# A change to a kernel

A Trainium2 kernel in Tile. Each change is traced through the code before it is run; then its result is given, and at the end why.

## The inputs

From the reference program:

~~~python
D_MODEL = 2048
BATCH = 1
SEQ = 512
DEPTH = 1
CTX_LEN = 256
GRID_W = 64
D_MIX = D_MODEL
D_SSD = D_MIX // 2
D_HYENA = D_MIX - D_SSD
SSD_HEAD_DIM = 64
SSD_HEADS = D_SSD // SSD_HEAD_DIM
SSD_GROUPS = 2
SSD_HPG = SSD_HEADS // SSD_GROUPS
SSD_STATE = 128
SSD_CONV = 3
SSD_CHUNK = 128
D_XBC = D_SSD + 2 * SSD_GROUPS * SSD_STATE
HY_SHORT = 3
HY_EMB = 33
HY_BANDS = (HY_EMB - 1) // 2
HY_ORDER = 64
HY_TARGET = 1e-2
HY_FAST_PCT = 0.3
HY_SLOW_PCT = 1.5
D_FF = -(-8 * D_MODEL // (3 * 256)) * 256
N_IN = D_SSD + D_XBC + 2 * SSD_HEADS + 3 * D_HYENA
RMS_EPS = 1e-6
POS_THETA = 10000.0
kernel_name = 'hymba_ssd_hyena_diffusion_block'
~~~

The reference program's inputs, by name, type and shape:

~~~text
x: float32 [1, 512, 2048]
c: float32 [1, 2048]
ctx: float32 [1, 256, 2048]
c_ctx: float32 [2048]
w_ada: float32 [1, 2048, 12288]
b_ada: float32 [1, 12288]
norm_mix_pre: float32 [1, 2048]
norm_mix_post: float32 [1, 2048]
norm_ffn_pre: float32 [1, 2048]
norm_ffn_post: float32 [1, 2048]
w_in: float32 [1, 2048, 5664]
ssd_conv_w: float32 [1, 3, 1536]
ssd_conv_b: float32 [1, 1536]
ssd_a_log: float32 [1, 2, 16]
ssd_dt_bias: float32 [1, 2, 16]
ssd_d: float32 [1, 16]
ssd_norm: float32 [1, 1024]
hy_conv_w: float32 [1, 3, 3072]
hy_conv_b: float32 [1, 3072]
hy_w1: float32 [1, 33, 64]
hy_b1: float32 [1, 64]
hy_w2: float32 [1, 64, 64]
hy_b2: float32 [1, 64]
hy_w3: float32 [1, 64, 64]
hy_b3: float32 [1, 64]
hy_w4: float32 [1, 64, 2048]
hy_freq: float32 [1, 64]
hy_bias: float32 [1, 1024]
w_out: float32 [1, 2048, 2048]
w_gate: float32 [1, 2048, 5632]
w_up: float32 [1, 2048, 5632]
w_down: float32 [1, 5632, 2048]
~~~

## The kernel

This version passes the check below. Parts that the changes do not touch are left out, as marked.

~~~python
from contextlib import ExitStack
import numpy as np
import concourse.bass as bass
import concourse.tile as tile
from concourse import mybir
from concourse._compat import with_exitstack
F32 = mybir.dt.float32
F32R = mybir.dt.float32r
BF16 = mybir.dt.bfloat16
AF = mybir.ActivationFunctionType
ALU = mybir.AluOpType
PSUM = bass.MemoryType.PSUM
DRAM = bass.MemoryType.DRAM
D = 2048
L = 512
LC = 256
KT = D // 128
NFF = 5632
# ... lines 19 to 24 stand in the diff
AX = 3
AH = 2
A0 = 2
AZ = 3
AW = 1
PC = 1.3
PX = 0.65
YC = 1
FG = 2
FP = 2
FQ = (1,)
YF = 5
YT = 2
PS = 1.6
# ... lines 39 to 41 left out
V_ADA = 0
# ... lines 43 to 45 left out
V_FPOST = 144
# ... lines 47 to 52 left out
V_N = 320
LE, GE, GT, LT = 0, 1, 2, 3
@with_exitstack
def block_kernel(ctx: ExitStack, tc: tile.TileContext, I: dict, out: bass.AP, dbg=None, stop=None):
    nc = tc.nc
    dbg = dbg or {}
    def pool(name, bufs=1, side="left", **kw):
        return tc.tile_pool(name=name, bufs=bufs, side=side, **kw)
    def act(o, i, f, bias=0.0, scale=1.0):
        nc.scalar.activation(out=o, in_=i, func=f, bias=bias, scale=scale)
    def stt(o, a, s, b, op0, op1):
        nc.vector.scalar_tensor_tensor(out=o, in0=a, scalar=s, in1=b, op0=op0, op1=op1)
    def tt(e, o, a, b, op):
        e.tensor_tensor(out=o, in0=a, in1=b, op=op)
    def mm(o, lhsT, rhs, start, stop):
        nc.tensor.matmul(o, lhsT, rhs, start=start, stop=stop)
    def dump(name, src):
        if name in dbg:
            nc.sync.dma_start(dbg[name], src)
    MUL, ADD, SUB, MAX, MIN = ALU.mult, ALU.add, ALU.subtract, ALU.max, ALU.min
    cst = ctx.enter_context(pool("cst"))
    big = ctx.enter_context(pool("big"))
    wp = ctx.enter_context(pool("wp"))
    acc_ps = ctx.enter_context(tc.tile_pool(name="acc_ps", bufs=4, space=PSUM))
# ... lines 77 to 83 stand in the diff
        return f"{s}_{uniq[0]}"
    def acc():
        return acc_ps.tile([128, 512], F32, tag="acc", name=nm("acc"))
    def aux():
        return aux_ps.tile([128, 512], F32, tag="aux", name=nm("aux"))
    ident = cst.tile([128, 128], F32, name="ident")
    ones = cst.tile([128, 128], F32, name="ones")
    nhalf = cst.tile([128, 4], F32, name="nhalf")
    vec = cst.tile([128, V_N], F32, name="vec")
    bc = cst.tile([128, 80], F32, name="bc")
    cc = cst.tile([128, KT, 2], F32, name="cc")
    mod = cst.tile([128, 8, 16], F32, name="mod")
    cst.tile([128, 40], F32, name="pad0")
    nc.gpsimd.memset(ones, 1.0)
# ... lines 98 to 105 stand in the diff
    credit = [0.0]
    def pump():
        credit[0] = min(credit[0] + pace[0], 4.0)
        while credit[0] >= 1 and (urgent or fillers):
            q = urgent or fillers
            try:
                next(q[0])
                credit[0] -= 1
            except StopIteration:
                q.pop(0)
    def drain(nxt=()):
        flush(nxt)
        while urgent or fillers:
            for _ in (urgent or fillers).pop(0):
                pass
    def wraw(ap):
        raw = wp.tile([128, 1024], F32, tag="raw", bufs=3, name=nm("raw"))
        n = ap.shape[-1]
        nc.sync.dma_start(raw[:, :n], ap)
        return raw
    def wload(ap, eng=nc.vector):
        raw = wraw(ap)
        n = ap.shape[-1]
        hi = wp.tile([128, 1024], F32R, tag="whi", bufs=3, name=nm("whi"))
        lo = wp.tile([128, 1024], F32R, tag="wlo", bufs=3, name=nm("wlo"))
        nc.scalar.copy(out=hi[:, :n], in_=raw[:, :n])
        tt(eng, lo[:, :n], raw[:, :n], hi[:, :n].bitcast(F32), SUB)
        return [(hi[:, o : min(o + 128, n)], lo[:, o : min(o + 128, n)]) for o in range(0, n, 128)]
    def wload_big(ap, q):
        raw = wraw(ap)
# ... lines 136 to 143 stand in the diff
    def split(hi, lo, src):
        nc.scalar.copy(out=hi, in_=src)
        tt(nc.vector, lo, src, hi.bitcast(F32), SUB)
    def mm3(o, wh, wl, xh, xl, first, last):
        mm(o, wh, xh, first, False)
        mm(o, wh, xl, False, False)
        mm(o, wl, xh, False, last)
    ahead, stash = [], []
    def push(w, body):
        if not isinstance(w, list):
            w = stash.pop(0) if stash else wload(w)
        ahead.append((w, body))
        if len(ahead) > 2:
            w, fn = ahead.pop(0)
            fn(w)
        return ahead[-1][0]
    def flush(nxt=()):
        nxt = list(nxt)
        while ahead or nxt:
            if nxt:
                stash.append(wload(nxt.pop(0)))
            if ahead:
                w, fn = ahead.pop(0)
                fn(w)
    def gemm(src, terms, c0, c1, then):
        n, job = len(terms), {}
        def body(half):
            def run(w):
                if half == 0:
                    job["p"] = acc()
                p = job["p"][:, : c1 - c0]
                for k8 in range(8):
                    k = half * 8 + k8
                    xh, xl = terms[k]
                    mm3(p, *w[k8], xh[:, c0:c1], xl[:, c0:c1], k == 0, k == n - 1)
                    if k8 % 4 == 3:
                        pump()
                if half == n // 8 - 1:
                    then(p)
            return run
        return [push(src[half], body(half)) for half in range(n // 8)]
    def ssq_add(pr, sq, nt, first, last):
        for t in range(nt):
            nc.tensor.matmul(pr[:, t : t + 1], sq[:, t * 128 : (t + 1) * 128], ones[:, 0:1],
                             start=first and t == 0, stop=last and t == nt - 1, skip_group_check=True)
    class Sumsq:
        def __init__(self, nt, acc=None, count=0):
            self.nt, self.n = nt, nt * 128
            self.acc, self.first, self.left, self.last = acc, True, count, []
        def add(self, src):
            self.left -= 1
            if self.first:
                self.first = False
                if self.acc is None:
                    self.acc = rsm.tile([128, 256], F32, tag="gs", bufs=2, name=nm("gs"))
                act(self.acc[:, : self.n], src, AF.Square)
                return
            sq = square(src, self.n)
            if self.left not in (0, 1):
                tt(nc.gpsimd, self.acc[:, : self.n], self.acc[:, : self.n], sq[:, : self.n], ADD)
            else:
                self.last.append(sq)
        def total(self):
            pr = aux()
            parts = [self.acc] + self.last
            for i, p in enumerate(parts):
                ssq_add(pr, p, self.nt, i == 0, i == len(parts) - 1)
            return pr
    def rstd_steps(sums, n, nt, dst):
        pr = sums.total()
        r4 = rsm.tile([128, 4], F32, tag="r4", name=nm("r4"))
        nc.vector.tensor_scalar(out=r4[:, :nt], in0=pr[:, :nt], scalar1=1.0 / n, scalar2=EPS, op0=MUL, op1=ADD)
        tt(nc.gpsimd, r4[:, :nt], r4[:, :nt], nhalf[:, :nt], ALU.pow)
        dg = rsm.tile([128, 4, 128], F32, tag="dg", name=nm("dg"))
        for t in range(nt):
            act(dg[:, t, :], ident, AF.Copy, scale=r4[:, t : t + 1])
# ... lines 220 to 223 left out
        nc.scalar.copy(out=dst, in_=pb[:, : nt * 128])
        yield
    def square(src, n):
        sq = rsm.tile([128, 512], F32, tag="sq", bufs=2, name=nm("sq"))
        act(sq[:, :n], src, AF.Square)
        return sq
    def pos_load(pl, pc_=None):
        pr_ = pl.tile([128, 8, 8], F32, name=nm("posr"))
        if pc_ is None:
            pc_ = pl.tile([128, 8, 64], F32, name=nm("posc"))
        nc.sync.dma_start(pr_, I["posr"])
        nc.sync.dma_start(pc_, I["posc"])
        return pr_, pc_
    def add_pos(eng, pos, o, xin, kt):
        if kt < 8:
            p = pos[0][:, kt, :].unsqueeze(2).broadcast_to([128, 8, 64])
        else:
            p = pos[1][:, kt - 8, :].unsqueeze(1).broadcast_to([128, 8, 64])
        tt(eng, o.rearrange("p (r c) -> p r c", r=8), xin.rearrange("p (r c) -> p r c", r=8), p, ADD)
    def modulated(hi, lo, xin, a, b, r, n):
        t = rsm.tile([128, 512], F32, tag="mt", bufs=2, name=nm("mt"))
        stt(t[:, :n], xin, a, r, MUL, MUL)
        act(hi, t[:, :n], AF.Identity, bias=b)
        stt(lo, t[:, :n], b, hi.bitcast(F32), ADD, SUB)
    def ada_steps(secs):
        for who, sec, slot in secs:
            for g in range(4):
                accv = wp.tile([128, 512], F32, tag="ada", name=nm("ada"))
                for pc in range(8):
                    raw = wraw(I["ada2"][sec - 1, g, pc])
                    for j in range(2):
                        kt = pc * 2 + j
                        w = raw[:, j * 512 : (j + 1) * 512]
# ... lines 257 to 259 left out
                        else:
                            stt(accv, w, cv, accv, MUL, ADD)
# ... lines 262 to 266 left out
                c0 = V_ADA + sec * 16 + g * 4
                tt(nc.vector, mod[:, slot, g * 4 : g * 4 + 4], pm[:, 0:4], vec[:, c0 : c0 + 4], ADD)
                yield
    ada_g = ada_steps([(0, 2, 4), (0, 3, 5), (0, 4, 6), (0, 5, 7)])
    def ada(n):
        for _ in range(n):
            next(ada_g, None)
    st_cm = pool("st", side="right")
    st = st_cm.__enter__()
    crow = st.tile([8, 512], F32, name="crow")
    nc.sync.dma_start(crow, I["crow"])
    nc.sync.dma_start(ident, I["ident"])
    pos = pos_load(st)
    xp = [st.tile([128, 4, 512], F32, name=f"xp{i}") for i in range(4)]
    for i in range(4):
        nc.sync.dma_start(xp[i], I["xT"][:, 4 * i : 4 * i + 4, :])
    nc.sync.dma_start(vec, I["vec"])
    rx = cst.tile([128, 512], F32, name="rx")
    cb = st.tile([128, 2, 2048], F32, name="cb")
    for w in range(2):
        for q in range(4):
            pb = aux()
            i = w * 4 + q
            mm(pb, ident[:8, i : i + 1].broadcast_to([8, 128]), crow, True, True)
            act(cb[:, w, q * 512 : (q + 1) * 512], pb, AF.Silu)
    wst = {}
    def start_gemm(k):
        for n, (wh, wl) in enumerate(wst.pop(k)):
            m = 128 if n < 5 else 32
            mm3(ps_start[n][:m], wh[:, :m], wl[:, :m], hh[k], hl[k], k == 0, k == KT - 1)
    def st_raw(ap):
        raw = st.tile([128, 1024], F32, tag="ada1", bufs=5, name=nm("ada1"))
        nc.sync.dma_start(raw, ap)
        return raw
    def st_wload(k):
        wst[k] = wload(I["w_start"][k], nc.gpsimd)
    axc = st.tile([128, 2, 16], F32, name="axc")
    psc = {}
    def scale_piece(g, pc):
        raw = st_raw(I["ada2"][0, g, pc])
        if pc == 0:
            psc[g] = aux()
        for j in range(2):
            kt = pc * 2 + j
            mm(psc[g][:2, :], cc[:, kt, :], raw[:, j * 512 : (j + 1) * 512], kt == 0, kt == KT - 1)
        if pc == 7:
            row = st.tile([2, 512], F32, tag="row", bufs=1, name=nm("row"))
            nc.scalar.copy(out=row, in_=psc[g][:2, :])
# ... lines 315 to 317 left out
            c0 = V_ADA + 16 + g * 4
            for w in range(2):
                tt(nc.vector, mod[:, 2 * w + 1, g * 4 : g * 4 + 4], pm[:, w : w + 8 : 2], vec[:, c0 : c0 + 4], ADD)
            stt(axc[:, 0, g * 4 : g * 4 + 4], mod[:, 1, g * 4 : g * 4 + 4], 1.0,
                vec[:, V_NPRE + g * 4 : V_NPRE + g * 4 + 4], ADD, MUL)
    def shift_piece(k):
        pt = st.tile([128, 2, 2], F32, tag="pt", bufs=3, name=nm("pt"))
        for half in range(2):
            raw = st_raw(I["ada1"][k, half])
            for w in range(2):
                jk = st.tile([128, 1024], BF16, tag="jk", bufs=1, name=nm("jk"))
                nc.vector.scalar_tensor_tensor(
                    out=jk, in0=raw, scalar=1.0, in1=cb[:, w, half * 1024 : (half + 1) * 1024], op0=MUL, op1=MUL,
                    accum_out=pt[:, w, half : half + 1])
        stt(mod[:, 0:4:2, k], pt[:, :, 0], vec[:, V_ADA + k : V_ADA + k + 1], pt[:, :, 1], ADD, ADD)
    class StartSum:
        def __init__(self):
            self.row, self.acc = aux(), st.tile([128, 512], F32, name="sx")
        def add(self, k, xk):
            if k == NSQ:
                act(self.acc, xk, AF.Square)
# ... lines 339 to 342 left out
            else:
                tt(nc.vector, self.acc, self.acc, sq, ADD)
        def total(self):
            mm(self.row[0:1, :], ones[:, 0:1], self.acc, NSQ == 0, True)
            row = st.tile([2, 512], F32, tag="row", bufs=1, name=nm("row"))
            nc.scalar.copy(out=row[0:1, :], in_=self.row[0:1, :])
# ... lines 349 to 362 left out
    for _ in r_steps:
# ... lines 364 to 434 left out
    def u_out(pv, px, j):
        v = hy1.tile([128, 512], F32, tag="hcv", bufs=3, name=nm("hv"))
        conv(v, pv, 512, V_HW, 24, V_HB, 16 + j)
        x1 = hy1.tile([128, 512], F32, tag="hcv", bufs=3, name=nm("hx1"))
# ... lines 439 to 481 left out
    nc.scalar.copy(out=dtT[:, 0:512], in_=ps_start[5][:32, :])
# ... lines 483 to 495 left out
    def xbc_done(j):
        def run(p):
            xbc_out(p, 512, j, BT[1] if j == 9 else None, place_x)
            ada(AX)
# ... lines 500 to 508 left out
    drain([I["w_dt"][0], I["w_dt"][1]])
# ... lines 510 to 519 left out
        nc.scalar.copy(out=dtT[:, 512:768], in_=p[:32, :])
# ... lines 521 to 537 left out
        act(e, e, AF.Exp, scale=-1.0)
# ... lines 539 to 552 left out
        for _ in range(4):
# ... lines 554 to 564 left out
    def cxbc_done(j):
        def run(p):
            xbc_out(p, 256, j, None, place_c)
# ... lines 568 to 571 left out
    drain([I["w_hy"][21, 0], I["w_hy"][21, 1]])
# ... lines 573 to 580 left out
    def states(td, B, g):
        ps = aux()
# ... lines 583 to 593 left out
    def ctx_states():
        prev = None
        for i in range(2):
            for g in range(2):
                for d in range(2):
# ... lines 599 to 603 left out
                    ps = states(t, Btc[:, c - 4, :], g)
# ... lines 605 to 611 left out
    drain([I["w_hy"][22, 0], I["w_hy"][22, 1]])
# ... lines 613 to 628 left out
    ah = sd.tile([128, 6, 32], F32R, name="ah")
    al = sd.tile([128, 6, 32], F32R, name="al")
# ... lines 631 to 639 left out
    def block_of(g, c, q4):
        ars = []
        for d in range(2):
            hi = of_heads(nc.gpsimd, f"arh{d}", 2 - d, F32R, ah.bitcast(F32), c, d, g, q4)
            lo = of_heads(nc.vector, f"arl{d}", 2 - d, F32R, al.bitcast(F32), c, d, g, q4)
# ... lines 645 to 653 left out
    def ssd():
        for g in range(2):
            seq = [3, 2, 1, 0, 1, 2, 3]
            ahead = []
# ... lines 658 to 664 left out
            for c in (3, 2, 1):
                ps = states(td, Bt[:, c, :], g)
# ... lines 667 to 672 left out
            for c in range(4):
                sl = slice(c * 128, (c + 1) * 128)
# ... lines 675 to 681 left out
                if c == 0:
                    block = block_of(g, 0, 0)
# ... lines 684 to 686 left out
                def diag(E, q4):
                    for r in range(4):
                        q = (q4 * 4 + r) * 64
                        nc.tensor.matmul(yd[:, q : q + 64], E[:, r, :], x[:, q : q + 64],
                                         start=q == 0, stop=q == 448, skip_group_check=True)
                for q4 in range(2):
                    ars, w = block
                    sg = aux()
                    for i, (d, ar) in enumerate(ars):
                        mm(sg, mr[:, d, :], ar, i == 0, i == 3)
                    if q4 == 0 or c < 3:
                        block = block_of(g, c + q4, 1 - q4)
                    E = sd.tile([128, 4, 128], F32, tag="E", bufs=2, name=nm("E"))
                    act(E.rearrange("p a b -> p (a b)"), sg, AF.Exp)
                    tt(nc.vector, E, E, sc.unsqueeze(1).broadcast_to([128, 4, 128]), MUL)
# ... lines 702 to 707 left out
                t1 = sd.tile([128, 512], F32, tag="t1", bufs=2, name=nm("t1"))
                t2 = sd.tile([128, 512], F32, tag="t2", bufs=1, name=nm("t2"))
                if c < 3:
                    td = xdd_of(x, c, 0, g)
                for d, H, t in ((0, Hf, t1), (1, Hb[c], t2)):
                    po = aux()
                    mm(po, CT[g][:, sl], H, True, True)
# ... lines 715 to 721 left out
                if c < 3:
                    ps = states(td, Bt[:, c, :], g)
                    Hn = sd.tile([128, 512], F32, tag="hf", bufs=2, name=nm("hf"))
                    advance(Hn, Hf, ps, c, 0, g)
                    Hf = Hn
                for _ in range(YT):
# ... lines 728 to 732 left out
                nc.scalar.copy(out=yt.rearrange("p a b -> p (a b)"), in_=pt)
                nc.sync.dma_start(ysd[g * 4 : g * 4 + 4, :, sl].rearrange("j p t -> p j t"), yt)
    fillers.append(ssd())
# ... lines 736 to 738 left out
    def x0_done(j):
        def run(p):
            x0 = hy1.tile([128, 512], F32, tag="hcv", bufs=3, name=nm("x0"))
            conv(x0, p, 512, V_HW, 24, V_HB, j)
            nc.sync.dma_start(x0d[j], x0)
            ada(A0)
        return run
    for j in range(8):
        gemm(I["w_hy"][j], hx, 0, 512, x0_done(j))
    drain([I["w_z"][0, 0], I["w_z"][0, 1]])
    for j in range(8):
        dump(f"ysT{j}", ysd[j])
    sd_cm.__exit__(None, None, None)
    hy1_cm.__exit__(None, None, None)
    sg_cm.__exit__(None, None, None)
    sp_cm.__exit__(None, None, None)
# ... lines 755 to 757 left out
    ysp = yst_cm.__enter__()
    ysT = [ysp.tile([128, 512], F32, name=f"ysT{j}") for j in range(8)]
    krd = dram.tile([4, 128, 9, 256], F32, name="krd")
    rn = rsm.tile([128, 8], F32, name="rn")
    fq_cm = pool("fq", side="right")
    fq = fq_cm.__enter__()
# ... lines 764 to 767 left out
    ml_cm = pool("ml", side="right")
    ml = ml_cm.__enter__()
    zp = ml.tile([33, 512], F32, name="zp")
    w1 = ml.tile([33, 64], F32, name="w1")
    w23 = ml.tile([64, 2, 64], F32, name="w23")
    hb = ml.tile([64, 4], F32, name="hb4")
# ... lines 774 to 781 left out
    def mlp():
        hin = zp
        for i in range(3):
            pm = aux()
            mm(pm[:64, :], w1 if i == 0 else w23[:, i - 1, :], hin, True, True)
            ag = ml.tile([64, 512], F32, tag="ag", name=nm("ag"))
            kq = ml.tile([64, 512], F32, tag="kq", name=nm("kq"))
# ... lines 789 to 791 left out
            nc.vector.tensor_scalar(out=kq, in0=kq, scalar1=MAGIC, scalar2=None, op0=SUB)
            for part in (C1, C2, C3):
                stt(ag, kq, -part, ag, MUL, ADD)
            nc.vector.tensor_scalar(out=ag, in0=ag, scalar1=PI, scalar2=-PI, op0=MIN, op1=MAX)
            hn = h3 if i == 2 else ml.tile([64, 512], F32, tag="hn", name=nm("hn"))
# ... lines 797 to 800 left out
    def z_tile(j):
        def run(p):
            sz = rsm.tile([128, 512], F32, tag="mt", bufs=2, name=nm("sz"))
            act(sz, p, AF.Silu)
            tt(nc.vector, ysT[j], ysT[j], sz, MUL)
            gs.add(ysT[j])
            ada(AZ)
        nc.sync.dma_start(ysT[j], ysd[j])
        gemm(I["w_z"][j], hx, 0, 512, run)
    fillers.append(mlp())
    z_tile(0)
    drain([I["w_z"][1, 0], I["w_z"][1, 1]])
    dump("h3", h3)
    ml_cm.__exit__(None, None, None)
    for t, n in ((tcos, "t_cos"), (tsin, "t_sin"), (tny, "t_ny")):
        nc.sync.dma_start(t, I[n])
    fw_cm = pool("fw", side="right")
    fw = fw_cm.__enter__()
    def filt():
        for q in range(4):
# ... lines 821 to 826 left out
            for t in range(4):
                ph = aux()
                mm(ph, h3[:, t * 128 : (t + 1) * 128], w4, True, True)
                tt(nc.vector, hw[:, t], ph.rearrange("p (d c) -> p d c", d=2),
                   win[:, t, :].unsqueeze(1).broadcast_to([128, 2, 256]), MUL)
                ab = fw.tile([128, 2, 256], F32, tag="ab", bufs=2, name=nm("ab"))
# ... lines 833 to 842 left out
            fd = fw.tile([128, 4, 256], F32, tag="fd", name=nm("fd"))
            tt(nc.vector, fs, hw[:, :, 0, :], hw[:, :, 1, :], ADD)
            tt(nc.vector, fd, hw[:, :, 0, :], hw[:, :, 1, :], SUB)
# ... lines 846 to 851 left out
            for dst, src, op in ((ce, fs, ADD), (co, fs, SUB), (se, fd, SUB), (so, fd, ADD)):
                tt(nc.vector, dst, src[:, 0:2, :], src[:, 2:4, :], op)
            nc.scalar.copy(out=c2, in_=ce[:, 0, :])
            nc.scalar.copy(out=c2[0:1, :], in_=co[0:1, 0, :])
            nc.scalar.copy(out=co[0:1, 0, :], in_=fs[0:1, 0, :])
            nc.scalar.copy(out=so[0:1, 0, :], in_=fd[0:1, 2, :])
# ... lines 858 to 860 left out
            for i in range(0, 9, 2):
                n = min(i + 2, 9) - i
                pk = aux()
                for u in range(i, i + n):
                    tab, m = (tcos, u) if u < 4 else (tsin, u - 4) if u < 8 else (tny, 0)
                    src = (ce, ce, co, co, se, se, so, so, ce)[u]
                    for t in range(2):
                        rhs = c2 if u == 1 and t == 0 else src[:, t, :]
                        mm(pk[:, (u - i) * 256 : (u - i + 1) * 256], tab[:, t, m * 128 : (m + 1) * 128], rhs, t == 0, t == 1)
                o = kr[:, i : i + n, :].rearrange("p a b -> p (a b)")
                if i % 4:
                    nc.scalar.copy(out=o, in_=pk[:, : n * 256])
                else:
                    nc.vector.tensor_copy(out=o, in_=pk[:, : n * 256])
                yield
            pn = aux()
            for jj in range(2):
                mm(pn[:, jj : jj + 1], asum[:, jj * 128 : (jj + 1) * 128], ones[:, 0:1], True, True)
            rq = rn[:, 2 * q : 2 * q + 2]
            nc.vector.tensor_scalar(out=rq, in0=pn[:, 0:2], scalar1=1e-6, scalar2=None, op0=ADD)
            nc.vector.reciprocal(out=rq, in_=rq)
            nc.sync.dma_start(krd[q], kr)
            dump(f"kr{q}", kr)
    fillers.append(filt())
    pace[0] = PF
# ... lines 886 to 893 stand in the diff
        stt(mlo[j], ysT[j], sn, mh[j].bitcast(F32), MUL, SUB)
    drain()
    urgent.append(rstd_steps(gs, D // 2, 4, rx))
    fw_cm.__exit__(None, None, None)
    fq_cm.__exit__(None, None, None)
    yst_cm.__exit__(None, None, None)
    yt_cm = pool("yt", side="right")
    ytp = yt_cm.__enter__()
    yTa = ytp.tile([128, 16, 512], F32, name="yTa")
    yT = [yTa[:, n, :] for n in range(16)]
    cn_cm = pool("cn", side="right")
    cn = cn_cm.__enter__()
    ucos = cn.tile([128, 6, 128], F32, name="ucos")
# ... lines 907 to 911 left out
    def chain():
        for q in range(4):
# ... lines 914 to 919 left out
            for m in range(4):
                pc = aux()
                for s, tab in ((0, ucos), (1, usin)):
                    parts = [(m, m ^ s)] if m < 2 else [(2 * m - 2, 0), (2 * m - 1, 1)]
                    for i, (b, d) in enumerate(parts):
                        mm(pc[:, s * 256 : (s + 1) * 256], tab[:, b, :], eo[:, s * 2 + d, :], i == 0, i == len(parts) - 1)
                tmp = cn.tile([128, 2, 256], F32, tag="tmp", bufs=2, name=nm("tmp"))
# ... lines 927 to 931 left out
                tt(nc.gpsimd, yr[:, m, :], yr[:, m, :], tmp[:, 0, :], SUB)
# ... lines 933 to 936 left out
            for _ in range(YC):
                yield
            for jj in range(2):
# ... lines 940 to 945 left out
                for s, (tab, src) in enumerate(((icos, yr), (isin, yi))):
                    for m, b, c, n in ((2, 2, 0, 2), (0, 0, s, 1), (1, 1, 1 - s, 1), (3, 4, 0, 2)):
                        c0 = s * 256 + c * 128
                        nc.tensor.matmul(
                            pp[:, c0 : c0 + n * 128], src[:, m, jj * 128 : (jj + 1) * 128],
                            tab[:, b : b + n, :].rearrange("p a b -> p (a b)"), start=m == 2, stop=m == 3,
                            skip_group_check=True)
                    if s == 0:
                        yield
                ps = cn.tile([128, 512], F32, tag="ps", name=nm("ps"))
                act(ps, pp, AF.Copy, scale=rn[:, j : j + 1])
                yy = cn.tile([128, 512], F32, tag="yy", name=nm("yy"))
                uv = cn.tile([128, 2, 2, 128], F32, tag="uv", name=nm("uv"))
                p4 = ps.rearrange("p (s d t) -> p s d t", s=2, d=2)
                for d, op in enumerate((ADD, SUB)):
                    tt(nc.gpsimd, uv[:, d], p4[:, :, 0, :], p4[:, :, 1, :], op)
                tt(nc.gpsimd, yy[:, 256:384], uv[:, 0, 0], uv[:, 0, 1], ADD)
                tt(nc.gpsimd, yy[:, 255:127:-1], uv[:, 0, 0], uv[:, 0, 1], SUB)
                tt(nc.gpsimd, yy[:, 511:383:-1], uv[:, 1, 0], uv[:, 1, 1], ADD)
                tt(nc.gpsimd, yy[:, 0:128], uv[:, 1, 0], uv[:, 1, 1], SUB)
                stt(yy, ut, vec[:, V_HBIAS + j : V_HBIAS + j + 1], yy, MUL, ADD)
                tt(nc.vector, yy, yy, x0, MUL)
                split(mh[8 + j], mlo[8 + j], yy)
                dump(f"yhy{j}", yy)
                yield
    fillers.append(chain())
    pace[0] = PC
    def y_first(n):
        def run(p):
            while urgent:
                for _ in urgent.pop(0):
                    pass
            tt(nc.vector, yT[n], p, rx, MUL)
            ada(AW)
        return run
    for n in range(16):
# ... lines 982 to 993 stand in the diff
    tt(nc.vector, gp, mod[:, 4, :], vec[:, V_NPOST : V_NPOST + 16], MUL)
    def xr_load():
        for k in range(KT):
            nc.sync.dma_start(xr[k], I["xT"][:, k, :])
            add_pos(nc.gpsimd, pos, xr[k], xr[k], k)
            yield
    fx = [None] * KT
    def junction(h, prs):
        sl = slice(h * 256, h * 256 + 256)
        yield from rstd_steps(prs, D, 2, rx[:, sl])
        pr2 = Sumsq(2, count=16)
        for k in range(KT):
# ... lines 1006 to 1018 stand in the diff
    pace[0] = PX
    stt(a2, mod[:, 6, :], 1.0, vec[:, V_FPRE : V_FPRE + 16], ADD, MUL)
    def y_second(n, h, prs, last):
        sl = slice(h * 256, h * 256 + 256)
        def run(p):
            tt(nc.vector, yT[n][:, sl], yT[n][:, sl], p, ADD)
            prs.add(yT[n][:, sl])
            if last:
                while fillers:
                    for _ in fillers.pop(0):
                        pass
                fillers.append(junction(h, prs))
                pace[0] = (PJ0, PJ1)[h]
        return run
    kept = {}
    order = [list(range(16)), [13, 14, 15, 9, 10, 11, 12] + list(range(9))]
    for h in range(2):
        prs = Sumsq(2, count=16)
        for n in order[h]:
            src = kept.get(n)
            if src is None:
                src = wload_big(I["w_out"][n, 1], n - 9) if 9 <= n < 13 else I["w_out"][n, 1]
            kept[n] = gemm([src], [(mh[8 + k], mlo[8 + k]) for k in range(8)], h * 256, h * 256 + 256,
                           y_second(n, h, prs, n == order[h][-1]))[0]
            if n < 9:
# ... lines 1044 to 1064 stand in the diff
        gate_up(i, 0, 256)
    drain(I["w_gate"][0])
# ... lines 1067 to 1079 stand in the diff
                n = q * 2 + s
                p = acc()[:, : c1 - c0]
# ... lines 1082 to 1108 stand in the diff
        sl = slice(h * 256, h * 256 + 256)
        prs = Sumsq(2, count=16)
        def run(n):
            prs.add(y2[n][:, sl])
            act(y2[n][:, sl], y2[n][:, sl], AF.Copy, scale=gp[:, n : n + 1])
            if n == 15:
                fillers.append(finish(h, prs))
        return run
    kept = [None] * 8
    for h in range(2):
        done = last_done(h)
        for q in range(8):
            if not h and q > 2:
# ... lines 1122 to 1130 stand in the diff
    om = (f(1.0) / (f(10000.0) ** (np.arange(q, dtype=f) / f(q)))).astype(f)
    def emb(n):
        a = (np.arange(n, dtype=f)[:, None] * om).astype(np.float64)
        return np.concatenate([np.sin(a), np.cos(a)], -1).astype(f)
    C = {}
    C["posr"] = emb(8).T.reshape(8, 128, 8).transpose(1, 0, 2)
    C["posc"] = emb(64).T.reshape(8, 128, 64).transpose(1, 0, 2)
    C["ident"] = np.eye(128, dtype=f)
    j, l = np.arange(128)[:, None], np.arange(128)[None, :]
    C["masks"] = np.stack([j <= l, j >= l, j > l, j < l], 1).astype(f)
    t = np.linspace(0.0, 1.0, L, dtype=f)
    w = (f(2.0 * np.pi) * np.arange(L, dtype=f) / f(L)).astype(f)
    fb = np.linspace(1e-4, 15, 16, dtype=f)
    a = (fb[:, None] * w[None, :]).astype(f).astype(np.float64)
    tm = np.concatenate([np.arange(257), np.arange(511, 256, -1)])
    C["zpos"] = np.concatenate([t[None], np.cos(a), -np.sin(a)], 0).astype(f)[:, tm]
    lo, hi = np.log(1e-2) / 1.5, np.log(1e-2) / 0.3
    deltas = np.abs(np.linspace(lo, hi, 1024, dtype=f))
    win = np.exp((-t[:, None] * deltas[None, :]).astype(np.float64)).astype(f)[tm]
    C["win"] = win.reshape(4, 128, 4, 256).transpose(2, 1, 0, 3)
    th = 2 * np.pi / 1024
# ... lines 1152 to 1154 left out
    C["t_cos"] = kt(np.cos(th * ((jj * m) % 1024)), 2)
    ts = np.sin(th * ((jj * m) % 1024))
    ts[0] = np.where(m[0] % 2 == 0, 0.0, np.where(m[0] % 4 == 1, 1.0, -1.0))
    C["t_sin"] = kt(ts, 2)
    ny = np.cos(th * ((jj * m[:, :128]) % 1024))
# ... lines 1160 to 1165 left out
    wt = np.full((512, 1), 1 / 512.0)
    wt[0] = 0.5 / 512
    for name, u in (("cos", uc), ("sin", us)):
        near, far = u[:, :128], u[:, :127:-1]
        odd = [x[lo : lo + 128] / 2 for lo in (256, 384) for x in (near + far, near - far)]
        blocks = np.stack([near[:128], near[128:256]] + odd, 0)
        w6 = np.stack([wt[lo : lo + 128] for lo in (0, 128, 256, 256, 384, 384)], 0)
# ... lines 1173 to 1175 left out
def _layout(a):
    f = np.float32
    a = {k: np.asarray(v, dtype=f) for k, v in a.items()}
    R = _constants()
# ... lines 1180 to 1184 left out
    R["xT"] = a["x"][0].T.reshape(KT, 128, L).transpose(1, 0, 2)
    R["ctxT"] = a["ctx"][0].T.reshape(KT, 128, LC).transpose(1, 0, 2)
    R["cc"] = np.stack([cols(a["c"][0]), cols(a["c_ctx"])], -1)
    wi = a["w_in"][0]
    z, xbc, dtw, hy = wi[:, :1024], wi[:, 1024:2560], wi[:, 2560:2592], wi[:, 2592:]
    R["w_z"], R["w_xbc"], R["w_hy"] = stat(z), stat(xbc[:, :1280]), stat(hy)
    R["w_dt"] = stat(np.concatenate([dtw, np.zeros((D, 96), f)], 1))[0]
    R["w_start"] = np.concatenate(
        [xbc[:, 1280:], xbc[:, 1024:1152], hy[:, 2048:2176], hy[:, 1024:1152], dtw], 1
    ).reshape(KT, 128, 672)
    wa = a["w_ada"][0]
    R["ada2"] = wa.reshape(8, 2, 128, 6, 4, 512).transpose(3, 4, 0, 2, 1, 5).reshape(6, 4, 8, 128, 1024)[1:]
    R["ada1"] = wa[:, :D].reshape(2, 1024, KT, 128).transpose(2, 0, 3, 1)
    R["crow"] = np.stack([a["c"][0], a["c_ctx"]]).reshape(8, 512)
    R["w_out"], R["w_gate"], R["w_up"] = stat(a["w_out"][0]), stat(a["w_gate"][0]), stat(a["w_up"][0])
    R["w_down"] = (
        a["w_down"][0].reshape(NCHUNK, 4, 128, 8, 2, 128).transpose(0, 3, 2, 4, 1, 5).reshape(NCHUNK, 8, 128, 1024)
    )
    R["vec"] = np.concatenate(
# ... lines 1204 to 1207 left out
    R["bc"] = np.tile(
        np.concatenate([a["ssd_dt_bias"][0].reshape(-1), a["ssd_a_log"][0].reshape(-1), a["ssd_d"][0]])[None], (128, 1))
    R["hy_w1"] = a["hy_w1"][0]
    R["hy_w23"] = np.stack([a["hy_w2"][0], a["hy_w3"][0]], 1)
    R["hy_b"] = np.stack([a["hy_b1"][0], a["hy_b2"][0], a["hy_b3"][0], a["hy_freq"][0]], 1)
    R["hy_w4"] = a["hy_w4"][0].reshape(64, 2, 4, 256).transpose(2, 0, 1, 3).reshape(4, 64, 512)
    return {k: np.ascontiguousarray(v, dtype=f) for k, v in R.items()}
def kernel(**inputs):
# ... lines 1216 to 1220 left out
    out = nc.dram_tensor("out_0_dram", (KT, 128, L), F32, kind="ExternalOutput").ap()
# ... lines 1222 to 1226 left out
~~~

## The check

Each version is built for the chip and then run in the instruction-level simulator with its race detector on. The run must end, and the outputs must be finite and agree with the reference within bounds. A version can fail by a data race, a semaphore race, a deadlock, NaN or inf, wrong values, a read of memory that it has not written, or a refusal by the build. The simulator fills memory that was never written with NaN and refuses most reads of bytes that still belong to an earlier tile. Tile gives a tile its slot at its first write; tiles of one tag take their slots in the order in which the code first writes them, while other ready work may be reordered; a deadlock over slots is found when the kernel is built.

## Change 1, to the kernel above

~~~diff
--- before.py
+++ after.py
@@ -19,6 +19,7 @@
 NCHUNK = NFF // 512
 EPS = 1e-6
 NA = 6
+NJ = NA // 2
 LEAD = 2
 NSQ = 0
 PF = 1.2
@@ -77,7 +78,8 @@
     aux_ps = ctx.enter_context(tc.tile_pool(name="aux_ps", bufs=4, space=PSUM))
     dram = ctx.enter_context(tc.tile_pool(name="dram", bufs=1, space=DRAM))
     rsm = ctx.enter_context(pool("rsm"))
-    rsm.tile([128, 16], F32, name="pad1")
+    rsm.tile([128, 64], F32, name="pad1")
+    wp.tile([128, 16], F32, name="pad2")
     uniq = [0]
     def nm(s):
         uniq[0] += 1
@@ -98,8 +100,10 @@
     nc.gpsimd.memset(nhalf, -0.5)
     nc.sync.dma_start(cc, I["cc"])
     act(cc, cc, AF.Silu)
-    hh = [big.tile([128, 520], F32R, tag=f"h{k}", name=f"hh{k}")[:, 0:512] for k in range(KT)]
-    hl = [big.tile([128, 520], F32R, tag=f"l{k}", name=f"hl{k}")[:, 0:512] for k in range(KT)]
+    def block(tag, name, o=16):
+        return big.tile([128, 576], F32R, tag=tag, name=name)[:, o : o + 512]
+    hh = [block(f"h{k}", f"hh{k}") for k in range(KT)]
+    hl = [block(f"l{k}", f"hl{k}") for k in range(KT)]
     hx = [(hh[k], hl[k]) for k in range(KT)]
     urgent, fillers = [], []
     pace = [0]
@@ -136,8 +140,8 @@
         parts = []
         for i in range(2):
             o = i * 512
-            hi = big.tile([128, 520], F32R, tag=f"h{q * 2 + i}", name=nm("bhi"))[:, 0:512]
-            lo = big.tile([128, 520], F32R, tag=f"l{q * 2 + i}", name=nm("blo"))[:, 0:512]
+            hi = block(f"h{q * 2 + i}", nm("bhi"))
+            lo = block(f"l{q * 2 + i}", nm("blo"))
             split(hi, lo, raw[:, o : o + 512])
             parts += [(hi[:, c : c + 128], lo[:, c : c + 128]) for c in range(0, 512, 128)]
         return parts
@@ -886,8 +890,8 @@
     for j in range(1, 8):
         z_tile(j)
     flush(I["w_out"][n, 0] for n in range(2))
-    mh = [big.tile([128, 520], F32R, tag=f"h{k}", name=f"mh{k}")[:, 0:512] for k in range(KT)]
-    mlo = [big.tile([128, 520], F32R, tag=f"l{k}", name=f"ml{k}")[:, 0:512] for k in range(KT)]
+    mh = [block(f"h{k}", f"mh{k}") for k in range(KT)]
+    mlo = [block(f"l{k}", f"ml{k}") for k in range(KT)]
     for j in range(8):
         sn = vec[:, V_SN + j : V_SN + j + 1]
         act(mh[j], ysT[j], AF.Copy, scale=sn)
@@ -982,12 +986,11 @@
         gemm([I["w_out"][n, 0]], [(mh[k], mlo[k]) for k in range(8)], 0, 512, y_first(n))
     drain([I["w_out"][0, 1], I["w_out"][1, 1]])
     cn_cm.__exit__(None, None, None)
-    fa_cm = pool("fa")
-    fa = fa_cm.__enter__()
+    x1d = dram.tile([16, 128, 512], F32, name="x1d")
+    hd = dram.tile([44, 128, 512], F32, name="hd")
     jn_cm = pool("jn", side="right")
     jn = jn_cm.__enter__()
-    posc = fa.tile([128, 520], F32, tag="ah", bufs=NA, name="posc")
-    pos = pos_load(jn, posc[:, 0:512].rearrange("p (k c) -> p k c", k=8))
+    pos = pos_load(jn)
     xr = [jn.tile([128, 512], F32, name=f"xr{k}") for k in range(KT)]
     gp = rsm.tile([128, 16], F32, name="gp")
     a2 = rsm.tile([128, 16], F32, name="a2")
@@ -1006,13 +1009,13 @@
             stt(yT[k][:, sl], yT[k][:, sl], gp[:, k : k + 1], rx[:, sl], MUL, MUL)
             tt(nc.vector if k % 2 else nc.gpsimd, yT[k][:, sl], yT[k][:, sl], xr[k][:, sl], ADD)
             pr2.add(yT[k][:, sl])
+            nc.sync.dma_start(x1d[k][:, sl], yT[k][:, sl])
             yield
         yield
         yield from rstd_steps(pr2, D, 2, rx[:, sl])
         for k in range(KT):
             if h == 0:
-                fx[k] = (big.tile([128, 520], F32R, tag=f"h{k}", name=f"fh{k}")[:, 0:512],
-                         big.tile([128, 520], F32R, tag=f"l{k}", name=f"fl{k}")[:, 0:512])
+                fx[k] = (block(f"h{k}", f"fh{k}", 0), block(f"l{k}", f"fl{k}", 0))
             modulated(fx[k][0][:, sl], fx[k][1][:, sl], yT[k][:, sl], a2[:, k : k + 1], mod[:, 5, k : k + 1], rx[:, sl], 256)
             yield
     fillers.append(xr_load())
@@ -1044,21 +1047,14 @@
                 del kept[n]
     for n in range(16):
         dump(f"y{n}", yT[n])
-    acts = {}
     def gate_up(i, c0, c1):
         n = c1 - c0
         pg = []
         def up_done(pu):
-            if i not in acts:
-                h = fa.tile([128, 520], F32R, tag="ah", bufs=NA, name=nm("ah"))[:, 0:512]
-                l = fa.tile([128, 520], F32R, tag="al", bufs=NA, name=nm("al"))[:, 0:512]
-                acts[i] = (h, l)
             sg = rsm.tile([128, 512], F32, tag="mt", bufs=2, name=nm("sg"))
             act(sg[:, :n], pg[0], AF.Silu)
             tt(nc.vector, sg[:, :n], sg[:, :n], pu, MUL)
-            split(acts[i][0][:, c0:c1], acts[i][1][:, c0:c1], sg[:, :n])
-            if n == 512:
-                ada(1)
+            nc.sync.dma_start(hd[i][:, c0:c1], sg[:, :n])
         gemm(I["w_gate"][i], fx, c0, c1, pg.append)
         gemm(I["w_up"][i], fx, c0, c1, up_done)
     for i in range(NA):
@@ -1067,13 +1063,208 @@
     for k in range(KT):
         dump(f"x1{k}", yT[k])
     jn_cm.__exit__(None, None, None)
-    ff_cm = pool("ff")
-    ff = ff_cm.__enter__()
-    y2a = ff.tile([128, 16, 512], F32, name="y2a")
-    y2 = [y2a[:, n, :] for n in range(16)]
+    yt_cm.__exit__(None, None, None)
+    gu_cm = pool("gu")
+    gu = gu_cm.__enter__()
+    tx = []
+    def sums_of_x():
+        for k in range(8):
+            xb = gu.tile([128, 4, 256], F32, tag="ra", bufs=4, name=nm("xb"))
+            tb = gu.tile([128, 4, 256], F32, tag="ra", bufs=4, name=nm("tb"))
+            for i, q in enumerate((k, k + 8)):
+                tt(nc.vector, xb[:, 2 * i : 2 * i + 2, :].rearrange("p a b -> p (a b)"),
+                   fx[q][0].bitcast(F32), fx[q][1].bitcast(F32), ADD)
+            yield
+            tt(nc.vector, tb[:, 0:4:2, :], xb[:, 1:4:2, :], xb[:, 0:2, :], SUB)
+            tt(nc.vector, tb[:, 1, :], xb[:, 3, :], tb[:, 0, :], SUB)
+            tt(nc.vector, tb[:, 3, :], tb[:, 1, :], xb[:, 2, :], SUB)
+            yield
+            th = gu.tile([128, 4, 256], F32R, tag=f"th{k}", name=f"th{k}")
+            tl = gu.tile([128, 4, 256], F32R, tag=f"tl{k}", name=f"tl{k}")
+            split(th, tl, tb)
+            tx.append((th, tl))
+            yield
+    fillers.append(sums_of_x())
     pace[0] = 1
     for i in range(NA):
         gate_up(i, 256, 512)
+    while fillers:
+        for _ in fillers.pop(0):
+            pass
+    def moving(j, k):
+        if j in (0, 1, 6):
+            q, o = ((k, 0), (k + 8, 0))[j] if j < 2 else (k + 8, 256)
+            return fx[q][0][:, o : o + 256], fx[q][1][:, o : o + 256]
+        b = {2: 2, 3: 0, 4: 1, 5: 3}[j]
+        return tx[k][0][:, b, :], tx[k][1][:, b, :]
+    late, pend = [], []
+    def feed(raw, body):
+        hi = wp.tile([128, 1024], F32R, tag="whi", bufs=3, name=nm("whi"))
+        lo = wp.tile([128, 1024], F32R, tag="wlo", bufs=3, name=nm("wlo"))
+        nc.scalar.copy(out=hi, in_=raw)
+        if pend:
+            pend.pop()()
+        pend.append(lambda: tt(nc.vector, lo, raw, hi.bitcast(F32), SUB))
+        for op in late:
+            op()
+        late.clear()
+        ahead.append(([(hi[:, c : c + 128], lo[:, c : c + 128]) for c in range(0, 1024, 128)], body))
+        if len(ahead) > 2:
+            w, fn = ahead.pop(0)
+            fn(w)
+    def quads():
+        for j in range(NJ, 22):
+            for mat in ("w_gate", "w_up"):
+                yield j, mat
+    def qload(tag, ap):
+        p, n = (gu, 4) if tag == "ra" else (wp, 3)
+        raw = p.tile([128, 1024], F32, tag=tag, bufs=n, name=nm("rq"))
+        nc.sync.dma_start(raw, ap)
+        return raw
+    gate = {}
+    def quad(j, mat, r11, r12, nxt):
+        src, m1, m2 = I[mat], 2 * j, 2 * j + 1
+        ps = {}
+        R = gu.tile([128, 4, 256], F32, tag="R", bufs=2, name=nm("R"))
+        def body(i):
+            def run(w):
+                if i in (0, 2, 4, 5):
+                    ps[i] = acc()
+                b, o = {0: (0, 0), 1: (0, 1), 2: (2, 0), 3: (2, 1), 4: (4, 0), 5: (5, 1), 6: (5, 0)}[i]
+                p = ps[b][:, o * 256 : o * 256 + 256]
+                for k in range(8):
+                    xh, xl = moving(i, k)
+                    wh, wl = w[k]
+                    nc.tensor.matmul(p, wh, xh, start=k == 0, stop=False, skip_group_check=True)
+                    nc.tensor.matmul(p, wh, xl, start=False, stop=False, skip_group_check=True)
+                    nc.tensor.matmul(p, wl, xh, start=False, stop=k == 7, skip_group_check=True)
+                if i == 4:
+                    late.append(early)
+                if i == 6:
+                    late.append(end)
+            return run
+        def early():
+            p12, p75, p6 = ps[0], ps[2], ps[4]
+            nc.scalar.copy(out=R[:, 0, :], in_=p12[:, 0:256])
+            tt(nc.vector, R[:, 0, :], p6[:, 0:256], R[:, 0, :], SUB)
+            tt(nc.vector, R[:, 2, :], R[:, 0, :], p75[:, 0:256], SUB)
+            tt(nc.vector, R[:, 1:4:2, :], R[:, 0:4:2, :], p75[:, 256:512].unsqueeze(1).broadcast_to([128, 2, 256]), ADD)
+            nc.scalar.copy(out=R[:, 0, :], in_=p12[:, 0:256])
+            tt(nc.vector, R[:, 0, :], R[:, 0, :], p12[:, 256:512], ADD)
+        def end():
+            tt(nc.vector, R[:, 1:3, :], R[:, 1:3, :], ps[5].rearrange("p (a b) -> p a b", a=2), SUB)
+            if mat == "w_gate":
+                act(R[:, 0, :], R[:, 0, :], AF.Silu)
+                act(R[:, 1, :], R[:, 1, :], AF.Silu, scale=-1.0)
+                act(R[:, 2:4, :], R[:, 2:4, :], AF.Silu)
+                gate[j] = R
+            else:
+                g = gate.pop(j)
+                tt(nc.vector, R[:, 0, :], R[:, 0, :], g[:, 0, :], MUL)
+                stt(R[:, 1, :], R[:, 1, :], -1.0, g[:, 1, :], MUL, MUL)
+                tt(nc.vector, R[:, 2:4, :], R[:, 2:4, :], g[:, 2:4, :], MUL)
+                nc.sync.dma_start(hd[m1 : m1 + 2].rearrange("m p t -> p m t"), R.rearrange("p (m a) b -> p m (a b)", m=2))
+        r21 = qload("raw", src[m2, 0])
+        r22 = qload("raw", src[m2, 1])
+        feed(r11, body(0))
+        feed(r12, body(1))
+        tt(nc.vector, r11, r11, r21, ADD)
+        feed(r11, body(2))
+        tt(nc.vector, r21, r21, r22, ADD)
+        feed(r21, body(3))
+        if nxt:
+            nxt.append(qload("ra", I[nxt[1]][2 * nxt[0], 0]))
+        tt(nc.vector, r11, r11, r22, ADD)
+        feed(r11, body(4))
+        if nxt:
+            nxt.append(qload("ra", I[nxt[1]][2 * nxt[0], 1]))
+        feed(r22, body(5))
+        tt(nc.vector, r11, r11, r12, ADD)
+        feed(r11, body(6))
+    todo = [list(q) for q in quads()]
+    todo[0] += [qload("ra", I[todo[0][1]][2 * todo[0][0], i]) for i in range(2)]
+    for n, q in enumerate(todo):
+        quad(*q, todo[n + 1] if n + 1 < len(todo) else None)
+    while pend:
+        pend.pop()()
+    first = [wload(I["w_down"][0, 0])]
+    for op in late:
+        op()
+    late.clear()
+    w, fn = ahead.pop(0)
+    fn(w)
+    first.append(wload(I["w_down"][1, 0]))
+    for op in late:
+        op()
+    late.clear()
+    w, fn = ahead.pop(0)
+    fn(w)
+    for op in late:
+        op()
+    late.clear()
+    stash.extend(first)
+    gu_cm.__exit__(None, None, None)
+    fd_cm = pool("fd")
+    fd = fd_cm.__enter__()
+    fd.tile([128, 16], F32, name="pad3")
+    y2_cm = pool("y2", side="right")
+    y2p = y2_cm.__enter__()
+    y2a = y2p.tile([128, 16, 512], F32, name="y2a")
+    y2 = [y2a[:, n, :] for n in range(16)]
+    NS = 10
+    acts = {}
+    def act_load(i):
+        raw = fd.tile([128, 2, 512], F32, tag="st", bufs=3, name=nm("st"))
+        nc.sync.dma_start(raw, hd[i : i + 2].rearrange("m p t -> p m t"))
+        for b in range(2):
+            s = (i + b) % (16 + NS)
+            if 8 <= s < 8 + NS:
+                h = fd.tile([128, 512], F32R, tag=f"ah{s}", name=nm("ah"))
+                l = fd.tile([128, 512], F32R, tag=f"al{s}", name=nm("al"))
+            else:
+                s = s if s < 8 else s - NS
+                h, l = block(f"h{s}", nm("ah")), block(f"l{s}", nm("al"))
+            split(h, l, raw[:, b, :])
+            acts[i + b] = (h, l)
+    def down_piece(c, q, ps, first, last, done):
+        def run(wt):
+            for s in range(2):
+                if first:
+                    ps.append(acc())
+                for k in range(4):
+                    ah, al = acts[c * 4 + k]
+                    mm3(ps[s], *wt[s * 4 + k], ah, al, first and k == 0, last and k == 3)
+                if last:
+                    done(q * 2 + s, ps[s])
+            pump()
+        push(I["w_down"][c, q], run)
+    def early_loads(i0, i1):
+        for i in range(i0, i1, 2):
+            act_load(i)
+            yield
+    for g, (ca, cb) in enumerate(((0, 5), (5, 10))):
+        def done(n, p):
+            if g == 0:
+                nc.scalar.copy(out=y2[n], in_=p)
+            else:
+                tt(nc.vector, y2[n], y2[n], p, ADD)
+        for q in range(8):
+            ps = []
+            if g == 0 and q == 6:
+                fillers.append(early_loads(20, 26))
+            if g == 1 and q == 6:
+                fillers.append(early_loads(40, 44))
+            for c in range(ca, cb):
+                if q == 0:
+                    for i in range(c * 4, c * 4 + 4, 2):
+                        if i not in acts:
+                            act_load(i)
+                if g == 0:
+                    ada(1)
+                down_piece(c, q, ps, c == ca, c == cb - 1, done)
+    drain([I["w_down"][NCHUNK - 1, 0], I["w_down"][NCHUNK - 1, 1]])
+    ada(1000)
+    tt(nc.vector, gp, mod[:, 7, :], vec[:, V_FPOST : V_FPOST + 16], MUL)
     def down(c, q, c0, c1, done, w=None):
         def run(wt):
             for s in range(2):
@@ -1082,27 +1273,22 @@
                 for k in range(4):
                     ah, al = acts[c * 4 + k]
                     mm3(p, *wt[s * 4 + k], ah[:, c0:c1], al[:, c0:c1], k == 0, k == 3)
-                if c == 0:
-                    nc.scalar.copy(out=y2[n][:, c0:c1], in_=p)
-                else:
-                    tt(nc.vector, y2[n][:, c0:c1], y2[n][:, c0:c1], p, ADD)
+                tt(nc.vector, y2[n][:, c0:c1], y2[n][:, c0:c1], p, ADD)
                 done(n)
                 pump()
         return push(I["w_down"][c, q] if w is None else w, run)
-    for c in range(NCHUNK):
-        for i in range(max(c * 4 + NA - 4, NA), min(c * 4 + NA, 44)):
-            gate_up(i, 0, 512)
-        for q in range(8 if c < NCHUNK - 1 else 0):
-            down(c, q, 0, 512, lambda n: None)
-    ada(1000)
-    tt(nc.vector, gp, mod[:, 7, :], vec[:, V_FPOST : V_FPOST + 16], MUL)
     def finish(h, prs):
         sl = slice(h * 256, h * 256 + 256)
+        x1 = [y2p.tile([128, FG, 256], F32, tag="x1", bufs=3, name=nm("x1"))]
+        nc.sync.dma_start(x1[0], x1d[0:FG, :, sl].rearrange("n p t -> p n t"))
         yield from rstd_steps(prs, D, 2, rx[:, sl])
         for n in range(0, 16, FG):
+            if n + FG < 16:
+                x1.append(y2p.tile([128, FG, 256], F32, tag="x1", bufs=3, name=nm("x1")))
+                nc.sync.dma_start(x1[-1], x1d[n + FG : n + 2 * FG, :, sl].rearrange("n p t -> p n t"))
             y = y2a[:, n : n + FG, sl]
             tt(nc.vector, y, y, rx[:, sl].unsqueeze(1).broadcast_to([128, FG, 256]), MUL)
-            tt(nc.gpsimd if n // FG % FP in FQ else nc.vector, y, y, yTa[:, n : n + FG, sl], ADD)
+            tt(nc.gpsimd if n // FG % FP in FQ else nc.vector, y, y, x1.pop(0), ADD)
             nc.sync.dma_start(out[n : n + FG, :, sl].rearrange("n p t -> p n t"), y)
             yield
     def last_done(h):
@@ -1122,9 +1308,8 @@
                 kept[q] = wload_big(I["w_down"][NCHUNK - 1, q], q - 3)
             kept[q] = down(NCHUNK - 1, q, h * 256, h * 256 + 256, done, kept[q])
     drain()
-    ff_cm.__exit__(None, None, None)
-    fa_cm.__exit__(None, None, None)
-    yt_cm.__exit__(None, None, None)
+    y2_cm.__exit__(None, None, None)
+    fd_cm.__exit__(None, None, None)
 def _constants():
     f = np.float32
     q = D // 4
~~~

### Trace

1. Hunks in order.
- Constants: `NJ = NA // 2` = 3.
- Pools: `pad1` grows to 256 bytes and `pad2` adds 64 bytes in `wp`.
- `block(...)`: tags h0..h15 and l0..l15 go from 520 to 576 columns and are viewed at offset 16 (0 for `fx`). Used by `hh`/`hl`, `wload_big`, `mh`/`mlo`.
- `fa` is removed. DRAM tiles `x1d` and `hd` are added, and `posc` moves into `jn`.
- `junction`: stores `yT[k]` to `x1d`.
- `gate_up`: stores to `hd` and no longer fills `acts`; its `ada(1)` goes.
- New pool `gu` (tags ra, R, th, tl), with `sums_of_x`, `feed`, `quad` (seven products per 2x2 block), and accumulators `ps[0]`, `ps[2]`, `ps[4]`, `ps[5]`.
- New pools `fd` and `y2`, with `act_load`, `down_piece` and a two-group down projection.
- `down` always adds. `finish` reads `x1d`. The pool exits change.

2. `block`: offset 16 plus 512 is 528, within 576. `fx` uses 0:512. `moving` takes columns 0:256 or 256:512 of the returned view, so nothing leaves a tile.

3. Space. The `gu` phase holds ra 16384 + R 8192 + th/tl 65536 = 90112. The last phase holds `fd` 64 + 12288 + 40960 = 53312, and `y2` 32768 + 6144 = 38912, together 92224.
Under both: `big` 32 x 2304 = 73728, `wp` 36864 + 2048 + 64 = 38976, `rsm` 256+2048+32+2048+4096+4096+32+64+64 = 12736, and `cst` 5504, sum 130944. The peak is 223168 bytes.
The Trainium skill's page "SBUF — State Buffer" gives 224 KiB active (229376) and about 208 KiB (212992) after a descriptor scratch.
The passing code has 66560 + 38912 + 12544 + 5504 + 24960 (`fa`) + 32768 (`yt`) + 33024 (`jn`) = 214272, already above 212992. So the 208 KiB figure is not the limit in force, and 223168 is under 229376. The exact limit stands in omitted lines, so a small risk stays open.

4. `sums_of_x`: `xb` = (B11, B12, B21, B22). `xb[:, 1:4:2] - xb[:, 0:2]` gives tb0 = B12-B11 and tb2 = B22-B12. tb1 = B22-tb0, and tb3 = tb1-B21. All inputs come from `fx`. Are both halves of `fx` written? `drain(I["w_gate"][0])` stands before it and empties the fillers, `junction(1)` included. Closed.

5. `quad` arithmetic. Products: p1 = A11·B11, p2 = A12·B21, q7 = (A11+A21)·tb2, q5 = (A21+A22)·tb0, q6 = (A11+A21+A22)·tb1, q4 = A22·tb3, q3 = (A11+A21+A22+A12)·B22.
`early` gives R0 = q6-p1, R2 = R0-q7, R1 = R0+q5, R3 = R2+q5, then R0 = p1+p2. `end` subtracts q3 from R1 and q4 from R2.
In the seven-product identity with row 2 of A negated, C12 = p1-q6-q5+q3 = -R1, C21 = q6-p1-q7-q4 = R2, and C22 = R3. The sign of R1 is met by `scale=-1.0` for the gate and by `-1.0` in the `stt` for the up matrix. The missing SUB is therefore correct.

6. PSUM in `quad`. Columns 0:256 and 256:512 of `ps[0]` are two groups in one bank, each with `start=k == 0`. The second start clears the bank's bits, not its data, and the first group has already ended, since body(1) follows body(0). The same holds for `ps[2]` and for `ps[5]` (body 5, then 6). Every vector instruction in `early` and `end` has at most one PSUM input. Legal.

7. In-place sums against the delayed `lo`. Does `tt(nc.vector, r11, r11, r21, ADD)` alter `r11` before its `lo` is emitted? feed(r12) runs `pend.pop()()`, which emits lo(r11), before that add. lo(r21) is emitted in feed 4, after r21 += r22, which is the value body(3) wants. lo(r11) for body(4) is emitted in feed 5, before r11 += r12. Each closure holds its own call's locals. Closed.

8. Slots in `quad`. whi has 3 slots: feed n writes hi(n), and body n-3 ran in feed n-1. lo(n) is written in feed n+1, before body n runs in feed n+2. acc has 4: `early` is emitted in the next quad's feed 0 before body(5) takes the fourth, and `end` is emitted in feed 2 before the next body(0). R has 2: the next gate's first write comes in the quad after it, after the previous up's `end`. ra has 4: r11 of quad n-1 is last read in quad n's feed 0, before the first new ra load of quad n. No cycle.

9. Exit from `quad`: `ahead` holds bodies 5 and 6. The first `wload` takes the slot freed by body 4, `early` runs, body 5 runs, the second `wload` follows, body 6 runs, and `end` runs. `ahead` is empty. `stash` holds w_down[0,0] and w_down[1,0], the same order as the first two pushes (q=0, c=0 and 1). Closed.

10. Activation slots. Index i uses s = i % 26: 0..7 and 18..25 are `big` blocks, 8..17 are `fd` tags. For `act_load(26)`, s = 0 was last read by piece (c=0, q=7), which has run by then. `early_loads(20, 26)` rewrites h10..h15, whose `fx` contents are last read by the quads. Closed.

11. The down loop. `push` runs an entry only when `len(ahead) > 2`, so bodies run two pushes late. Group g=0 makes 8 x 5 = 40 pushes. First trip: push (0,0), (1,0), then (2,0) runs (0,0), which appends two accumulators. Middle: (4,0) is the last of q=0; it runs two pushes later, still under g=0, and calls `done(0, ps[0])` and `done(1, ps[1])`, which copy. Last: after the 40th push, `ahead` still holds (3,7) and (4,7). No flush stands between the groups.

12. Which branch does the late `done` take? `def done(n, p):` tests `if g == 0:`. It has no default argument that binds `g`; `g` is the loop variable of `block_kernel`, read when `done` is called. The `done` object handed to `down_piece` for (4,7) is the first group's, but its `g` is the shared variable.

13. Under g=1, the push of (5,0) runs (3,7), which has `last` false. The push of (6,0) runs (4,7) with `last` true, so it calls `done(14, ps[0])` and `done(15, ps[1])` with g equal to 1. Both take `tt(nc.vector, y2[n], y2[n], p, ADD)`.

14. Who wrote `y2[14]` and `y2[15]` before that? `y2a` is a fresh tile of pool `y2`. Its only earlier writes are `nc.scalar.copy(out=y2[n], in_=p)` for n = 0..13 (q = 0..6). No memset covers it. So the add reads 512 columns of each of two unwritten slices. Those bytes, on the right side, last belonged to closed pools such as `yt` and `jn`, or were never written. Schedule does not matter, since the code emits no write at all.

15. Remaining places. `finish` reads `x1d`, which `junction` writes for all 16 tiles and both halves. x1 has 3 slots with at most two live. The pools close in stack order on each side. `ada(1)` runs 40 times in the down loop, and `ada(1000)` runs before `gp` is formed. No further fault.

16. Weighing: the space question of step 3 is only possible, while the late-bound `g` is certain on every schedule. The forecast is that the first failure is the simulator refusing the vector add's read of `y2[14]`, bytes not written under that tile. NaN or wrong sums would be only the later effect.

Verdict before the run: it reads memory that it has not written, or goes out of bounds (chance of passing: 4 in 100).

### Result

The version read memory that it had not written, or went out of bounds.

~~~text
RuntimeError: Attempt to read data for sbuf tensor y2a_19400 (id: 2523) accessed memory that's potentially conflicting with
  - R_2760_19100 (line 1128, id: 2500)
~~~

## Trying a fix

Steps 12 to 14 found this fault. The refused read of `y2a_19400` is the late group-0 add into unwritten `y2[14]`; the conflicting owner is `R_2760_19100`, from closed `gu`, rather than `yt` or `jn`. The repair must fix `g` when each `done` is defined.

~~~diff
--- before.py
+++ after.py
@@ -1244,5 +1244,5 @@
             yield
     for g, (ca, cb) in enumerate(((0, 5), (5, 10))):
-        def done(n, p):
+        def done(n, p, g=g):
             if g == 0:
                 nc.scalar.copy(out=y2[n], in_=p)
~~~

Piece (4,7) now keeps `g` at 0, so `y2[14]` and `y2[15]` are first written by the copy, as for n = 0 to 13, and group 1 adds afterwards. `down_piece` still passes two arguments, and no tile, slot or byte is added. What remains is a fault the refusal hid: values from the seven-product form, or the `x1` prefetches in `finish`. Recounting both finds nothing wrong, so passing is likely. Chance of passing: 88 in 100.

The patched version passed the check.

The run confirms the repair in the simulator; the patched version was not run on a chip. It cures the fault: binding `g` at the definition gives piece (4,7) its own group's branch; piece (3,7) has `last` false and never calls `done`. The try says that the repair must fix `g` at the definition, but that is only one way: a `flush()` between the groups would also run (4,7) while `g` is still 0. The patch adds no ordering and gives up no part of the change. The printed lines show no second place to mend, since `down_piece` receives `c`, `q`, `ps` and its flags as arguments.

## Why change 1 failed

A Python closure reads a loop variable when it is called, while a default argument is fixed when the function is defined. This deciding rule is Python's; the printed code shows that it applies to `g`, and the refusal comes from the message. Before the change, `down` chose its branch by `if c == 0`, and `c` was a parameter of that call, so running it two pushes late could not alter the choice.

A chip would be harmed too (not run): the code adds the first group's partial sums for `y2[14]` and `y2[15]` to stale bytes.

The trace in hindsight. The forecast was right, and steps 11 to 14 decided it by the real cause.

Step 14 is false in one place. It says the bytes "last belonged to closed pools such as `yt` and `jn`, or were never written". The refused bytes belonged to a tile of `gu`, which opened after both of those had closed. Although `gu` is a left pool, its 90112 bytes on top of 130944 reach 221056, likely up into the right-hand region.

The open doubt over space in step 3 is settled: the failing version was already built, and the patched version has the same tiles. Step 3's exact limit rested on left-out lines. The pass of the patched version also supports, in the simulator, what the trace says of the seven products, the slots and `x1d`.

To carry over. When callbacks are queued and run some pushes late, check every loop variable that they read at call time, above all for the entries still queued when the outer loop advances. Check which branch those last entries take and whether it reads a buffer that only the other branch writes first.
